# A change to a kernel

A Trainium2 kernel in Tile. Each change is traced through the code before it is run; then its result is given, and at the end why.

## The inputs

From the reference program:

~~~python
D_MODEL = 1024
BATCH = 1
SEQ = 512
DEPTH = 1
RET_HEADS = D_MODEL // 256
RET_QK_DIM = D_MODEL
RET_V_DIM = 2 * D_MODEL
RET_HEAD_QK = RET_QK_DIM // RET_HEADS
RET_HEAD_V = RET_V_DIM // RET_HEADS
RET_CHUNK = 128
ROPE_BASE = 10000.0
GN_EPS = 1e-5
CONV_DIM = D_MODEL
CONV_WIDTH = 31
LN_EPS = 1e-5
RMS_EPS = 1e-6
IN_SPLITS = (RET_QK_DIM, RET_QK_DIM, RET_V_DIM, RET_V_DIM, CONV_DIM, CONV_DIM, CONV_DIM, D_MODEL, D_MODEL)
IN_WIDTH = sum(IN_SPLITS)
MEM_LEN = 256
EPS = 1e-6
HEAD_DIM = 64
ATTN_WIDTH = D_MODEL // 2
ATTN_Q_HEADS = ATTN_WIDTH // HEAD_DIM
ATTN_KV_HEADS = 2
ATTN_REP = ATTN_Q_HEADS // ATTN_KV_HEADS
KV_WIDTH = ATTN_KV_HEADS * HEAD_DIM
WINDOW = 128
ATTN_BLOCK = 128
SGU_WIDTH = D_MODEL - ATTN_WIDTH
SGU_GROUP_DIM = 64
SGU_GROUPS = SGU_WIDTH // SGU_GROUP_DIM
SGU_CHUNK = 128
IN_WIDTH_2 = ATTN_WIDTH + 2 * KV_WIDTH + 2 * SGU_WIDTH
X_HEADS = 4
X_HEAD_DIM = D_MODEL // X_HEADS
N_GROUPS = 4
EXPERTS_PER_GROUP = 8
TOP_K = 2
MOE_BLOCK = 256
def setup_inputs(seed=0):
    out = dict(first_inputs(seed))
    for name, value in second_inputs(seed + 1).items():
        if name != "x":
            out[name + "_2"] = value
    return out
def setup_inputs(seed=0):
    import zlib
    import numpy as np
    out = dict(_drawn_inputs(seed))
    spreads = {}
    factors = {'conv_b': 4.25,
     'conv_ln_g': 4.19,
     'conv_ln_b': 8.0,
     'post_norm_g': 3.744,
     'q_norm_2': 2.953,
     'attn_sinks_2': 4.419,
     'sgu_norm_2': 4.14,
     'out_norm_sgu_2': 2.86,
     'norm_cross_2': 6.414,
     'norm_mem_2': 5.247,
     'cq_norm_2': 5.503,
     'ck_norm_2': 5.935,
     'norm_ffn_2': 8.0}
    for name, (base, spread) in spreads.items():
        noise = np.random.default_rng([zlib.crc32(name.encode()), seed]).standard_normal(out[name].shape)
        drawn = base * np.exp(spread * noise) if base else spread * noise
        out[name] = __import__('jax').numpy.asarray(drawn.astype(out[name].dtype))
    for name, factor in factors.items():
        out[name] = (out[name] * factor).astype(out[name].dtype)
    return out
~~~

## The kernel

This version passes the check below. Parts that the changes do not touch are left out, as marked.

~~~python
import math
from collections import deque
from contextlib import ExitStack
import numpy as np
import concourse.bass as bass
import concourse.tile as tile
from concourse import mybir
F32 = mybir.dt.float32
F32R = mybir.dt.float32r
I32 = mybir.dt.int32
BF16 = mybir.dt.bfloat16
U32 = mybir.dt.uint32
# ... lines 13 to 17 left out
T, D = 512, 1024
KT = D // 128
# ... lines 20 to 62 left out
def layouts(inp):
    d = {}
    d["ident"] = np.eye(128, dtype=np.float32)
# ... lines 66 to 68 left out
    d["sgwt"] = np.ascontiguousarray(np.asarray(inp["sgu_w_2"]).transpose(2, 0, 1))
    d["sgbt"] = np.ascontiguousarray(np.asarray(inp["sgu_b_2"]).T)
    d["rows"] = np.concatenate([np.asarray(inp[n]).reshape(-1) for n in R_SPEC])[None]
    d["gffn"] = np.ascontiguousarray(
        np.asarray(inp["norm_ffn_2"]).reshape(2, 128, 4).transpose(0, 2, 1).reshape(1, D))
    d["onorm"] = np.concatenate([np.asarray(inp["out_norm_attn_2"]), np.asarray(inp["out_norm_sgu_2"])])[None]
    d["wr"] = np.ascontiguousarray(np.concatenate(
        [np.asarray(inp["w_router_group_2"]), np.zeros((D, 4), np.float32)] + list(np.asarray(inp["w_router_expert_2"])), 1)
# ... lines 77 to 87 left out
def build(tc, I, out):
    nc = tc.nc
    V, A, G, PE = nc.vector, nc.scalar, nc.gpsimd, nc.tensor
    es = ExitStack()
    def pool(name, **kw):
        return tc.tile_pool(name=name, bufs=kw.pop("bufs", 1), reuse_waits="tile", **kw)
# ... lines 94 to 110 left out
    def mm(o, l, r, start, stop):
        PE.matmul(o, l, r, start=start, stop=stop)
    def mm3(o, ah, al, bh, bl, start, stop):
        mm(o, al, bh, start, False)
        mm(o, ah, bl, False, False)
        mm(o, ah, bh, False, stop)
# ... lines 117 to 124 left out
    def wload(parts, k0, nk=4):
        r = raws.next()
        c = 0
        for ap in parts:
# ... lines 129 to 138 left out
    def chunks(parts, kt):
        for k0 in range(0, kt, 4):
            r, n = wload(parts, k0)
            for s in range(2):
                yield k0 + 2 * s, *wsplit(r[:, 2 * s:2 * s + 2, :n], n, lo_engine[0]), n
    def proj_b(parts, xh, xl, kt, nbg=0, nbanks=4, between=()):
        b = [ps() for _ in range(nbanks)]
        between = dict(between)
        for k0, wh, wl, n in chunks(parts, kt):
# ... lines 148 to 156 left out
    def proj_a(parts, xh, xl, kt, nbg=0, tiles=NT):
        b = [ps() for _ in range(tiles)]
        for k0, wh, wl, n in chunks(parts, kt):
# ... lines 160 to 167 left out
    ident = cp.tile([128, 128], F32, name="ident")
    nc.scalar.dma_start(ident, I["ident"])
# ... lines 170 to 173 left out
    def rstd(o, ss, n, eps):
        V.tensor_scalar(o, ss, 1.0 / n, eps, OP.mult, OP.add)
        w = o.shape[1]
        G.tensor_tensor(o, o, mhalf[:, :w], op=OP.pow)
    def transpose(o, i):
        PE.transpose(o, i, ident[:i.shape[0], :i.shape[0]])
# ... lines 180 to 187 left out
    xscr = dp.tile([T, D], F32, name="xscr")
# ... lines 189 to 191 left out
    memt = zp.tile([128, 2, D], F32, name="memt")
    for m in range(2):
        nc.sync.dma_start(memt[:, m, :], I["mem_2"][0, m * 128:(m + 1) * 128, :])
    vec = cp.tile([128, V_N], F32, name="vec")
    nc.scalar.dma_start(vec, I["vec"])
# ... lines 197 to 199 left out
    junk = zp.tile([128, D], F32, name="junk")
# ... lines 201 to 219 left out
    def mem_scales():
        for m in range(2):
            A.activation(junk, memt[:, m, :], AF.Square, accum_out=ssm[:, m:m + 1])
        rstd(rsm, ssm, D, 1e-6)
        V.tensor_mul(rsm2, rsm, rsm)
    xt = zp.tile([128, NT, D], F32, name="xt")
    def x_load(m):
        nc.sync.dma_start(xt[:, m, :], I["x"][0, m * 128:(m + 1) * 128, :])
# ... lines 228 to 230 left out
    def ada_load(j, q):
        r = zp.tile([128, 4, 512], F32, name="adar", bufs=3)
        for i in range(2):
            c = i * D + j * 256
            nc.sync.dma_start(r[:, :, i * 256:i * 256 + 256],
                              I["w_ada"][0, q * 512:q * 512 + 512, c:c + 256].rearrange("(k p) n -> p k n", p=128))
# ... lines 237 to 242 left out
    def features(j):
        macc = zp.tile([128, 512], F32, name="macc", bufs=2)
        for q in range(2):
            if (j, q) not in adar:
                ada_next(1)
            r = adar.pop((j, q))
# ... lines 249 to 255 left out
        for i in range(4):
            mm(mo[:, i:i + 1], macc[:, i * 128:i * 128 + 128], onesf[:, :1], True, True)
# ... lines 258 to 277 left out
    def mem_proj(w):
# ... lines 279 to 291 left out
        for k0 in range(0, KT, 2):
            if k0 % 4 == 0:
                r = load(k0)
            if tb:
                mem_features(k0 // 2, tb.pop(0))
# ... lines 297 to 303 left out
    def key_norm(bk):
# ... lines 305 to 311 left out
        V.tensor_mul(by_tile(ss), by_tile(ss), rsm2.unsqueeze(2).to_broadcast([128, 2, 2]))
        rstd(rs, ss, 256, 1e-6)
        V.tensor_mul(by_tile(rs), by_tile(rs), rsm.unsqueeze(2).to_broadcast([128, 2, 2]))
        kns = []
        for m in range(2):
            kn = zp.tile([128, 2, 256], F32, name="kn", bufs=2)
            V.tensor_mul(kn, bk[m].rearrange("p (h d) -> p h d", h=2),
                         rs[:, 2 * m:2 * m + 2].unsqueeze(2).to_broadcast([128, 2, 256]))
            kns.append(kn)
        return kns
    def key_store(nb, kns):
# ... lines 323 to 332 left out
        G.dma_start(kscr[:, nb * 1024:nb * 1024 + 1024], kS.rearrange("p a b c -> p (a b c)"))
    def value_store(nb, bv):
        for m in range(2):
            vS = zp.tile([128, 512], F32, name="vS", bufs=2)
            A.activation(vS, bv[m], AF.Copy, scale=rsm[:, m:m + 1])
            G.dma_start(vscr[:, m * D + nb * 512:m * D + nb * 512 + 512], vS)
    ck, cv_ = I["w_ck_2"], I["w_cv_2"]
    EN = mybir.EngineType
    with tc.manual_schedule(engines={EN.PE, EN.DVE, EN.Activation}):
        bk = mem_proj(ck[:, :512])
        G.dma_start(cst, I["cst"])
# ... lines 344 to 352 left out
    rstd(rsx, ssx, D, 1e-6)
# ... lines 354 to 358 left out
    W = I["w_in"][0]
# ... lines 360 to 364 left out
    nc.sync.dma_start(pos, I["positions"].to_broadcast([128, T]))
# ... lines 366 to 379 left out
    nc.sync.dma_start(cw, I["cwt"])
# ... lines 381 to 388 left out
    def conv_half(hf):
# ... lines 390 to 394 left out
        for m in range(4):
# ... lines 396 to 399 left out
            st = {}
            def tap(j, k=k, ap=ap, st=st):
                if j == 0:
                    st["o"] = rp.tile([128, T], F32, name="cvo", bufs=2)
                    V.tensor_scalar(st["o"], ap[:, 0:T], cw[:, k, 0:1], vcol("conv_b", k), OP.mult, OP.add)
                else:
                    V.scalar_tensor_tensor(st["o"], ap[:, j:j + T], cw[:, k, j:j + 1], st["o"], op0=OP.mult, op1=OP.add)
                if j == 30:
                    if k == 0:
                        V.tensor_copy(csum, st["o"])
                    else:
                        V.tensor_add(csum, csum, st["o"])
                    G.dma_start(ascr[:, k, :], st["o"])
# ... lines 413 to 426 left out
    def ret_out(h, yH, yL, nbg):
        for nb in range(2):
            b = proj_b([I["w_ret_out"][0, h * 512:(h + 1) * 512, nb * 512:nb * 512 + 512]], yH, yL, 4, nbg)
# ... lines 430 to 438 left out
    for h in range(4):
        dec = rp.tile([128, T], F32, name="dec", bufs=1)
        G.dma_start(dec, I["dec"][h])
# ... lines 442 to 490 left out
        for it in range(NT):
# ... lines 492 to 495 left out
            st = sp.tile([128, 6], F32, name="bnst")
            V.bn_stats(st, b)
            mv = sp.tile([128, 2], F32, name="bnmv")
            V.bn_aggr(mv, st)
# ... lines 500 to 534 left out
    sgb = xp.tile([128, KT, T], F32, name="sgb")
    def gate_b(nb):
        b = proj_b(col(10240, nb), hH, hL, KT, 1)
        for m in range(4):
            A.activation(sgb[:, nb * 4 + m, :], b[m], AF.Sigmoid)
    gacc = xp.tile([128, D], F32, name="gacc")
    def ada_gate(k2):
        r = xp.tile([128, 2, D], F32, name="adg")
        G.dma_start(r, I["w_ada"][0, k2 * 256:k2 * 256 + 256, 2048:].rearrange("(k p) n -> p k n", p=128))
# ... lines 544 to 551 left out
    def gate_col():
        b = ps()
        for j in range(8):
            mm(b[:, j:j + 1], gacc[:, j * 128:j * 128 + 128], onesf[:, :1], True, True)
# ... lines 556 to 558 left out
    mm(mups, onesf, csum, True, True)
    gate_b(0)
    mu = xp.tile([128, T], F32, name="mu")
    V.tensor_scalar(mu, mups, 1.0 / D, None, OP.mult)
# ... lines 563 to 572 left out
    for m in range(NT):
        mm(b[:, m:m + 1], sqs[:, m * 128:m * 128 + 128], onesf[:, :1], True, True)
    rsl = sp.tile([128, 4], F32, name="rsl")
    rstd(rsl, b[:, :4], D, 1e-5)
    gate_b(1)
    b = ps()
    for m in range(NT):
        mm(b[:, m * 128:m * 128 + 128], rsl[:, m:m + 1].to_broadcast([128, 128]), ident, True, True)
# ... lines 581 to 597 left out
    for nb in range(2):
        b = proj_b([I["w_conv_out"][0, :, nb * 512:nb * 512 + 512]], cH, cL, KT)
        for m in range(4):
            k = nb * 4 + m
            V.tensor_mul(sgb[:, k, :], b[m], sgb[:, k, :])
            V.tensor_add(sgb[:, k, :], sgb[:, k, :], ya[:, k, :])
            split(gH[:, k, :], gL[:, k, :], sgb[:, k, :])
# ... lines 605 to 617 left out
    def alt(n, shape=(128, D)):
        two[n] += 1
        return lp.tile(list(shape), F32, name=f"{n}{two[n] % 2}")
    def gain(ap):
        g = alt("gain")
        G.dma_start(g, ap.to_broadcast([128, D]))
        return g
    def block(parts, kt=KT):
        return list(chunks(parts, kt))
    def tile_mm(ws, xh, xl, o):
        n = ws[0][3]
        kt = 2 * len(ws)
        for k0, wh, wl, _ in ws:
# ... lines 631 to 644 left out
    def norm_tile(x, g):
# ... lines 646 to 649 left out
        rstd(rs, ss, D, 1e-6)
        V.scalar_tensor_tensor(xs, x, rs, g, op0=OP.mult, op1=OP.mult)
        return xs
    gb = alt("gain")
    for nb in range(2):
        b = ps()
        for j in range(4):
            mm(b[:, j * 128:j * 128 + 128], gcol[:, nb * 4 + j:nb * 4 + j + 1].to_broadcast([128, 128]), ident, True, True)
        A.copy(gb[:, nb * 512:nb * 512 + 512], b)
    xr = [lp.tile([128, D], F32, name=f"xr{m}") for m in range(NT)]
    ssy = sp.tile([128, NT, 2], F32, name="ssy", bufs=1)
    g_mix = gain(I["norm_mix_2"].unsqueeze(0))
    xn, xT = [], []
    for nb in range(2):
        ws = block([I["w_out"][0, :, nb * 512:nb * 512 + 512]])
        s = slice(nb * 512, nb * 512 + 512)
        for m in range(NT):
            b = ps()
            tile_mm(ws, lambda k: gH[:, k, m * 128:m * 128 + 128], lambda k: gL[:, k, m * 128:m * 128 + 128], b)
            if nb == 1 and m > 1:
                xT.append(xtile(xn[m - 2]))
            A.copy(xr[m][:, s], b)
            A.activation(jk, b, AF.Square, accum_out=ssy[:, m, nb:nb + 1])
            if nb == 1:
                xi = lp.tile([128, D], F32, name=f"X{4 - m % 3}")
                G.dma_start(xi, I["x"][0, m * 128:(m + 1) * 128, :])
                s1 = sp.tile([128, 1], F32, name="ss1")
                V.tensor_add(s1, ssy[:, m, 0:1], ssy[:, m, 1:2])
                rs = sp.tile([128, 1], F32, name="rs1")
                rstd(rs, s1, D, 1e-6)
                V.scalar_tensor_tensor(xr[m], xr[m], rs, gb, op0=OP.mult, op1=OP.mult)
                V.tensor_add(xr[m], xr[m], xi)
                xn.append(norm_tile(xr[m], g_mix))
    p1.close()
    p5 = ExitStack()
    ap_ = p5.enter_context(pool("att"))
    pps.close()
    pps2 = ExitStack()
    pq = pps2.enter_context(pool("psum2", space=PSUM))
    def pmm():
        return pq.tile([128, 512], F32, name="pmm", bufs=3)
    def psc():
        return pq.tile([128, 512], F32, name="psc", bufs=2)
    def ptr():
        return pq.tile([128, 512], F32, name="ptr", bufs=2)
    def ppv():
        return pq.tile([128, 512], F32, name="ppv", bufs=1)
    psx[0] = ptr
    rows = ap_.tile([128, 904], F32, name="rows")
# ... lines 699 to 707 stand in the diff
    def bc(ap, n):
        return ap.unsqueeze(2).to_broadcast([128, ap.shape[1], n])
    W2 = I["w_in_2"]
    kT = ap_.tile([128, 2, 2, NT, 128], F32R, name="kT")
    vS = ap_.tile([128, NT, 128], F32, name="vS")
    r = raws.next().rearrange("p k n -> p (k n)").rearrange("p (k n) -> p k n", k=8)
    nc.sync.dma_start(r, W2[:, 512:768].rearrange("(k p) n -> p k n", p=128))
    wkv = []
    for s in range(2):
        w = [t.rearrange("p (k n) -> p k n", k=4) for t in wsp.next()]
        split(w[0], w[1], r[:, 4 * s:4 * s + 4, :], V)
        wkv.append(w)
    ws = block([W2[:, :512]])
    def xk(m):
        return (lambda k: xT[m][:, 0, k, :]), (lambda k: xT[m][:, 1, k, :])
    def head_norm(b, nh, g, o, perm):
        A.activation(jk[:, :nh * 64], b, AF.Square)
        ss = sp.tile([128, 8], F32, name="ss8")[:, :nh]
        V.tensor_reduce(ss, jk[:, :nh * 64].rearrange("p (h d) -> p h d", h=nh), AX.X, OP.add)
        rs = sp.tile([128, 8], F32, name="rs8")[:, :nh]
        rstd(rs, ss, 64, 1e-6)
        V.tensor_mul(o, b.rearrange("p (h d) -> p h d", h=nh), bc(rs, 64))
        V.tensor_mul(o, o, g[:, None, :].to_broadcast([128, nh, 64]))
    qb = []
    def kv_tile(m):
        b = psc() if m < 2 else pmm()
        for k in range(KT):
            w = wkv[k // 4]
            mm3(b[:, :256], xT[m][:, 0, k, :], xT[m][:, 1, k, :], w[0][:, k % 4], w[1][:, k % 4], k == 0, k == KT - 1)
        kn = ap_.tile([128, 2, 64], F32, name="kn", bufs=3)
        head_norm(b[:, :128], 2, kg, kn, False)
        A.copy(vS[:, m, :], b[:, 128:256])
        return kn
    def kv_keys(m, kn):
        bt = ptr()
        transpose(bt[:, :128], kn.rearrange("p h d -> p (h d)"))
        for s in range(2):
# ... lines 745 to 750 left out
    def q_mm(m):
        b = pmm()
        tile_mm(ws, *xk(m), b)
        return b
    def attend(m, b):
# ... lines 756 to 769 left out
        mask = cst[:, None, C_BAND + 256 - w:C_BAND + 256].to_broadcast([128, 2, w])
# ... lines 771 to 787 left out
        for j in range(4):
# ... lines 789 to 793 left out
                    transpose(bt[:, (s * nbk + q) * 128:(s * nbk + q) * 128 + 128], P[:, j, s, q * 128:q * 128 + 128])
            PT = ap_.tile([128, 512], F32, name="PT", bufs=1)
            if j % 2:
                V.tensor_copy(PT[:, :2 * w], bt[:, :2 * w])
            else:
                A.copy(PT[:, :2 * w], bt[:, :2 * w])
            for s in range(2):
                for q in range(nbk):
                    mm(bo[:, (s * 4 + j) * 64:(s * 4 + j) * 64 + 64],
                       PT[:, (s * nbk + q) * 128:(s * nbk + q) * 128 + 128],
                       vS[:, m0 + q, s * 64:s * 64 + 64], q == 0, q == nbk - 1)
        V.tensor_add(sm, sm, es_)
        V.reciprocal(sm, sm)
        t = ap_.tile([128, 8, 64], F32, name=f"at{m}")
        smh = sp.tile([128, 2, 4], F32, name="smh")
        V.tensor_copy(smh, sm.rearrange("p j s -> p s j"))
        V.tensor_mul(t, bo.rearrange("p (h d) -> p h d", h=8), bc(smh.rearrange("p s j -> p (s j)"), 64))
        at.append(t.rearrange("p h d -> p (h d)"))
    kns, qs = [], []
    def products(m):
        kns.append(kv_tile(m))
        qs.append(q_mm(m))
    products(0)
    products(1)
    for m in range(NT):
        if m < 2:
            xT.append(xtile(xn[m + 2]))
        kv_keys(m, kns[m])
        attend(m, qs[m])
        if m < 2:
            products(m + 2)
    ws = block([W2[:, 768:1280]])
    us = []
    for m in range(NT):
        b = pmm()
        tile_mm(ws, *xk(m), b)
        u = ap_.tile([128, 512], F32, name=f"u{m}")
        A.activation(u, b, AF.Gelu_apprx_tanh)
# ... lines 832 to 838 stand in the diff
        tile_mm(ws, *xk(m), b)
        vg = ap_.tile([128, 512], F32, name="qn")
        A.activation(vg, b, AF.Gelu_apprx_tanh)
        ss = sp.tile([128, 1], F32, name="ss1")
        A.activation(jk, vg, AF.Square, accum_out=ss)
        rs = sp.tile([128, 1], F32, name="rs1")
        rstd(rs, ss, 512, 1e-6)
        V.scalar_tensor_tensor(vg, vg, rs, sgn, op0=OP.mult, op1=OP.mult)
        bo = ppv()
        for g in range(8):
            mm(bo[:, g * 64:g * 64 + 64], sgw[:, g, :], vg[:, g * 64:g * 64 + 64], True, True)
        sg = ap_.tile([128, 8, 64], F32, name="qj")
        V.tensor_add(sg, bo.rearrange("p (g d) -> p g d", g=8), bc(sgb, 64))
        sg = sg.rearrange("p g d -> p (g d)")
        V.tensor_mul(sg, sg, us[m])
        ss = sp.tile([128, 2], F32, name="ss2")
        A.activation(jk, at[m], AF.Square, accum_out=ss[:, 0:1])
        A.activation(jk, sg, AF.Square, accum_out=ss[:, 1:2])
        rs = sp.tile([128, 2], F32, name="rs2")
        rstd(rs, ss, 512, 1e-6)
        xs = alt("xs")
        V.scalar_tensor_tensor(xs[:, :512], at[m], rs[:, 0:1], g_out[:, :512], op0=OP.mult, op1=OP.mult)
        V.scalar_tensor_tensor(xs[:, 512:], sg, rs[:, 1:2], g_out[:, 512:], op0=OP.mult, op1=OP.mult)
        mT.append(xtile(xs))
    def out_proj(w, xTs, nb, before=None, after=None):
        s = slice(nb * 512, nb * 512 + 512)
        ws = block([w[:, s]])
        for m in range(NT):
            b = pmm()
            tile_mm(ws, lambda k: xTs(m, 0, k), lambda k: xTs(m, 1, k), b)
            if before:
                before(m)
            V.tensor_add(xr[m][:, s], b, xr[m][:, s])
            if after:
                after(m)
    xn, xT = [], []
    g_crs = gain(I["norm_cross_2"].unsqueeze(0))
    mTs = lambda m, l, k: mT[m][:, l, k, :]
    out_proj(I["w_out_2"], mTs, 0)
    out_proj(I["w_out_2"], mTs, 1, lambda m: xT.append(xtile(xn[m - 2])) if m > 1 else None,
             lambda m: xn.append(norm_tile(xr[m], g_crs)))
    p5.close()
    p5 = ExitStack()
    ap_ = p5.enter_context(pool("crs"))
    p6 = ExitStack()
    op_ = p6.enter_context(pool("ot", side="right"))
    kT = ap_.tile([128, 4, 2, 256], F32, name="kT")
    nc.sync.dma_start(kT.rearrange("p h d m -> p (h d m)"), kscr)
# ... lines 887 to 893 stand in the diff
        for m in range(NT):
            b = pmm()
            tile_mm(ws, *xk(m), b)
            if nb == 0 and m < 2:
                xT.append(xtile(xn[m + 2]))
            ss = sp.tile([128, 2], F32, name="ss2")
            for h in range(2):
                A.activation(jk[:, :256], b[:, h * 256:h * 256 + 256], AF.Square, accum_out=ss[:, h:h + 1])
            rs = sp.tile([128, 2], F32, name="rs2")
            rstd(rs, ss, 256, 1e-6)
            qn = ap_.tile([128, 512], F32, name="qn", bufs=2)
            for h in range(2):
                s = slice(h * 256, h * 256 + 256)
                V.scalar_tensor_tensor(qn[:, s], b[:, s], rs[:, h:h + 1], cqg, op0=OP.mult, op1=OP.mult)
            bt = ptr()
            for j in range(4):
                transpose(bt[:, j * 128:j * 128 + 128], qn[:, j * 128:j * 128 + 128])
            qT = ap_.tile([128, 4, 128], F32, name="qT", bufs=2)
            A.copy(qT.rearrange("p j t -> p (j t)"), bt)
            bs = psc()
            for h in range(2):
                for dt in range(2):
                    mm(bs[:, h * 256:h * 256 + 256], qT[:, 2 * h + dt, :], kT[:, 2 * nb + h, dt, :], dt == 0, dt == 1)
            nm = sp.tile([128, 2], F32, name="nm2")
            V.tensor_reduce(nm, bs.rearrange("p (h t) -> p h t", h=2), AX.X, OP.max)
            V.tensor_scalar(nm, nm, -0.0625, None, OP.mult)
            P = ap_.tile([128, 2, 256], F32, name="P", bufs=2)
            sm = sp.tile([128, 2], F32, name="sm2")
            for h in range(2):
                A.activation(P[:, h], bs[:, h * 256:h * 256 + 256], AF.Exp, bias=nm[:, h:h + 1], scale=0.0625,
                             accum_out=sm[:, h:h + 1])
            V.reciprocal(sm, sm)
            for h in range(2):
                V.tensor_scalar(P[:, h], P[:, h], sm[:, h:h + 1], None, OP.mult)
            bt = ptr()
            for h in range(2):
                for q in range(2):
                    transpose(bt[:, (h * 2 + q) * 128:(h * 2 + q) * 128 + 128], P[:, h, q * 128:q * 128 + 128])
            PT = ap_.tile([128, 512], F32, name="PT", bufs=2)
            V.tensor_copy(PT, bt)
            bo = ppv()
            for h in range(2):
                for dt in range(2):
                    c = slice((2 * h + dt) * 128, (2 * h + dt) * 128 + 128)
                    f0 = (2 * nb + h) * 256 + dt * 128
                    for q in range(2):
                        mm(bo[:, c], vS[:, q, f0:f0 + 128], PT[:, (h * 2 + q) * 128:(h * 2 + q) * 128 + 128],
                           q == 0, q == 1)
            bb = bo.rearrange("p (k t) -> p k t", k=4)
            if nb == 0:
                o = op_.tile([128, 2, 4, 128], F32R, name=f"oT{m}")
            else:
                o = xslot([128, 2, 4, 128])
            oT.append(o)
            A.copy(o[:, 0], bb)
            V.tensor_sub(o[:, 1], bb, o[:, 0].bitcast(F32))
    p5.close()
    mp = es.enter_context(pool("moe"))
    pre = es.enter_context(pool("pre"))
    trib = mp.tile([128, 256], BF16, name="trib")
# ... lines 954 to 960 stand in the diff
    hm = []
    def mt_(name, *shape, dtype=F32):
        return mp.tile([128, *shape], dtype, name=name)
    def bcm(ap, n):
        return ap[:, None, :].to_broadcast([128, NT, n])
    lg = mt_("lg", NT, 40)
    v8 = mt_("v8", NT, 8)
    i8 = mt_("i8", NT, 8, dtype=U32)
    gi = mt_("gi", NT, 3)
    el = mt_("el", NT, 32)
    w8 = mt_("w8", NT, 8)
    j8 = mt_("j8", NT, 8, dtype=U32)
    o2 = mt_("o2", NT, 32)
    Mb = mt_("Mb", NT, 32, dtype=BF16)
    pre_ = mt_("pre", NT, 32, dtype=BF16)
    pm1 = mt_("pm1", NT, 32)
# ... lines 977 to 983 stand in the diff
    rb = []
    NE = 4
    iota64 = cst[:, None, C_IOTA:C_IOTA + 64].to_broadcast([128, NE, 64])
    def one_hot(o, m, places, E=V):
        ne = places.shape[1]
        E.tensor_tensor(o[:, m, :ne], iota64[:, :ne], bc(places, 64), OP.is_equal)
    def r_norm(m):
        x = xr[m]
        nc.scalar.dma_start(out[m * 128:m * 128 + 128, :], x)
        xs = alt("xs")
        ss = sp.tile([128, 1], F32, name="ss1")
        A.activation(xs, x, AF.Square, accum_out=ss)
        rt[m].update(xs=xs, ss=ss)
    def r_transpose(m):
        x = xr[m]
        h32 = mp.tile([128, KT, 128], F32, name="OH", bufs=2)
        for hf in range(2):
            b = ptr()
            for j in range(4):
                k = hf * 4 + j
                transpose(b[:, j * 128:j * 128 + 128], x[:, k * 128:k * 128 + 128])
            bb = b.rearrange("p (k t) -> p k t", k=4)
            A.copy(h32[:, hf * 4:hf * 4 + 4, :], bb)
        rt[m].update(h32=h32)
    def r_rstd(m):
        rt[m]["rs"] = sp.tile([128, 1], F32, name="rs1")
        rstd(rt[m]["rs"], rt[m]["ss"], D, 1e-6)
    def by_feature(ap):
        return ap.rearrange("t (c p k) -> t c k p", c=2, k=4)
    def tiles(ap):
        return ap.rearrange("t (c k p) -> t c k p", c=2, k=4)
    def r_scale(m):
        A.activation(tiles(rt[m]["xs"]), by_feature(xr[m]), AF.Copy, scale=rt[m]["rs"])
    def r_gain(m):
        V.tensor_mul(rt[m]["xs"], rt[m]["xs"], g_ffn)
        nc.scalar.dma_start(xscr[m * 128:m * 128 + 128, :], rt[m]["xs"])
    def r_high(m):
        h = xslot([128, 2, D])
# ... lines 1022 to 1025 left out
    def r_logits(m):
        b = rb[0][:, m * 40:m * 40 + 40]
        for k in range(KT):
            mm(b, rt[m]["h32"][:, k, :], wr[:, k, :], k == 0, k == KT - 1)
        rt[m].update(b=b)
    def r_choice(m):
# ... lines 1032 to 1045 left out
        elif m < NT - 1:
            V.tensor_add(pre_[:, m], pre_[:, m - 1], Mb[:, m])
    def r_place(m):
        b = rb[0][:, 160 + m * 32:192 + m * 32]
        if m:
            mm(b, trib[:, 128:], pre_[:, m - 1], True, False)
        mm(b, trib[:, :128], Mb[:, m], m == 0, True)
# ... lines 1053 to 1057 left out
    out_proj(I["w_co_2"], oTs, 0)
    ws = block([I["w_co_2"][:, 512:]])
# ... lines 1060 to 1067 left out
    for e in range(33):
        w1 = [("w1", e, c) for c in range(4)] if e < 32 else []
        w3 = [("w3", e, c) for c in range(4)] if e < 32 else []
        w2 = [("w2", e - 1, c) for c in range(4)] if e else []
        pieces += w1 + (w3 + w2 if e == 31 else w3[:2] + w2[:2] + w3[2:] + w2[2:])
    split_of, raw_of = {}, {}
    def piece_load(i):
        n, e, c = pieces[i]
        r = raws.next()
        w = I[n + "_2"][e]
        if n == "w2":
# ... lines 1079 to 1084 left out
            for j in range(2):
                raw_of[i + j] = r[:, j, :].rearrange("p (k n) -> p k n", k=2)
        else:
            nc.sync.dma_start(r, w[c * 256:c * 256 + 512, :].rearrange("(p k) n -> p k n", p=128))
            for j in range(2):
                raw_of[i + j] = r[:, 2 * j:2 * j + 2, :]
    def piece_hi(i):
        split_of[i] = [t.rearrange("p (k n) -> p k n", k=2) for t in wsp.next()]
        A.copy(split_of[i][0], raw_of[i])
    def piece_lo(i, E):
        E.tensor_sub(split_of[i][1], raw_of[i], split_of[i][0].bitcast(F32))
# ... lines 1096 to 1098 left out
    p8.enter_context(tc.manual_schedule(engines={EN.PE, EN.DVE, EN.Activation, EN.Pool}))
# ... lines 1100 to 1103 left out
    class Gather:
        def __init__(self, places, metas, gcol, ne, xget, OH=None):
            self.places, self.metas, self.gcol, self.ne, self.OH, self.k = places, metas, gcol, ne, OH, 0
            self.begun = deque()
            self.xg = [xget() for e in range(ne)]
        def start(self):
            if self.OH is None:
                self.OH = mp.tile([128, NT, NE, 64], F32R, name="OH", bufs=2)
                for m in range(NT):
                    one_hot(self.OH, m, self.places[:, m])
        def sums(self, b, k, tiles):
            w = self.ne * 64
            for l in range(2):
                for m in tiles:
                    mm(b[:, l * w:l * w + w], self.rows(k, l, m), self.OH[:, m, :self.ne], m == 0, m == NT - 1)
        def begin(self, k, bank):
            for l in range(2):
                for m in range(NT - 2):
                    if l == m == 0:
                        mm(bank, self.rows(k, l, m), self.OH[:, 0:NT + 1:NT].rearrange("p a e s -> p a (e s)"), True, False)
# ... lines 1124 to 1126 left out
        def rows(self, k, l, m):
            return hm[m][:, l, k * 128:k * 128 + 128]
        def more(self, bank, k, l, m, stop=False):
            mm(bank[:, l * 256:l * 256 + 256], self.rows(k, l, m), self.OH[:, m], False, stop)
        def step(self, n=1):
            ne, OH = self.ne, self.OH
            for k in range(self.k, self.k + n):
# ... lines 1134 to 1142 left out
                for e in range(ne):
                    o = self.xg[e][:, k, :].rearrange("p (l s) -> p l s", l=2)
# ... lines 1145 to 1149 left out
        def finish(self):
            ne, OH = self.ne, self.OH
            b = pget("pg")
            for e in range(ne):
                for m in range(NT):
                    mm(b[:64, e * 64:e * 64 + 34], OH[:, m, e, :].bitcast(F32), self.metas[:, m], m == 0, m == NT - 1)
            bb = b[:64, :ne * 64].rearrange("p (e c) -> p e c", e=ne)
            mg = mp.tile([128, NE], F32, name="mg", bufs=2)
# ... lines 1158 to 1160 left out
            ix = mp.tile([64, NE], F32, name="ix", bufs=2)
# ... lines 1162 to 1164 left out
            ii = mp.tile([64, NE], I32, name="ii", bufs=2)
# ... lines 1166 to 1170 left out
    def group(g, OH=None):
        return Gather(pm1[:, :, g * NE:g * NE + NE], meta, 2 + g * NE, NE, xgs.next, OH)
    def co(m, b, part):
        for k0, wh, wl, _ in ws[2 * part:2 * part + 2]:
# ... lines 1175 to 1224 left out
    OH0 = mp.tile([128, NT + 1, NE, 64], F32R, name="OH", bufs=2)
    V.memset(OH0[:, NT].bitcast(F32), 0.0)
    for m in range(2):
        r_place2(m)
        one_hot(OH0, m, pm1[:, m, :NE])
# ... lines 1230 to 1242 left out
    one_hot(OH0, 2, pm1[:, 2, :NE])
# ... lines 1244 to 1253 left out
    one_hot(OH0, 3, pm1[:, 3, :NE])
# ... lines 1255 to 1269 left out
        V.scalar_tensor_tensor(gs, ge, 1.0, gs, op0=OP.add, op1=OP.mult)
# ... lines 1271 to 1275 left out
        V.tensor_mul(el, el, bc(gs, 32))
        V.tensor_mul(o2, o2, bc(ge, 32))
        V.tensor_add(meta[:, :, 2:], el, o2)
    dat = mt_("dat", NT, 2, 2)
    pqv = mt_("pqv", NT, 2)
    pen = mt_("pen", NT, 2)
    pi = mt_("pi", NT, 2, dtype=I32)
    tg = mt_("tg", 32)
    ti = mt_("ti", 32, dtype=I32)
    def places():
        w32 = late_[:, 384:].rearrange("p (m e) -> p m e", m=NT)
        V.tensor_sub(el, Mb, o2)
        for c, o in enumerate((el, o2)):
            V.tensor_mul(w32, o, pm1)
            V.tensor_reduce(pqv[:, :, c], w32, AX.X, OP.add)
        V.tensor_scalar(pen, pqv, float(CAP), float(1 << 20), OP.is_gt, OP.mult)
        V.tensor_scalar(pqv, pqv, 32.0, -32.0, OP.mult, OP.add)
        V.tensor_add(pqv, pqv, gi[:, :, :2])
        V.tensor_add(pqv, pqv, pen)
        V.tensor_copy(pi, pqv)
    def table():
        for c, o in enumerate((gs, ge)):
            V.tensor_scalar(dat[:, :, c, 0], meta[:, :, 0], 1.0, None, OP.add)
            V.tensor_copy(dat[:, :, c, 1], o)
        for c in range(2):
            for m in range(NT):
                G.indirect_dma_start(out=slots[m], out_offset=bass.IndirectOffsetOnAxis(ap=pi[:, m, c:c + 1], axis=0),
                                     in_=dat[:, m, c, :], in_offset=None, bounds_check=CAP * 32 - 1, oob_is_err=False)
    def table_back():
        for m in range(NT):
            G.dma_start(rows[:64, 1, m * CAP:m * CAP + CAP], slots[m].rearrange("(s e) v -> s (e v)", e=32))
    def table_sum():
        t = rows[:64, 1, 512:512 + CAP]
        V.tensor_reduce(t, rows[:64, 1, :NT * CAP].rearrange("p (m v) -> p v m", m=NT), AX.X, OP.add)
        t = t.rearrange("p (e v) -> p e v", v=2)
        for l in range(2):
            V.tensor_copy(tg[l * 64:l * 64 + 64], t[:, :, 1])
        u = rows[:64, 1, 640:672]
# ... lines 1314 to 1319 stand in the diff
            mm(b, x[:, k, :], w[1][:, j, :], k == 0, False)
            mm(b, x[:, k, :], w[0][:, j, :], False, k == KT - 1)
    def up_whole(b, x, k0, w):
        for j in range(2):
            k = k0 + j
# ... lines 1325 to 1335 stand in the diff
            mm(b[:, c:c + 64], aS[:, q, f // 2 * 256 + f % 2:f // 2 * 256 + 256:2], cst[:, C_RR:C_RR + 64], True, True)
    def hidden(b):
        t = mp.tile([128, 256], F32, name="hs", bufs=2)
        A.activation(t, b[:, :256], AF.Silu)
        V.tensor_mul(t, t, b[:, 256:])
        hd = mp.tile([128, 4, 128], F32R, name="hd", bufs=2)
        t = t.rearrange("p (f s) -> p f s", f=4)
        split(hd[:, :, :64], hd[:, :, 64:], t)
        return hd
    def combine(yb, gate, idx, y=None):
        if y is None:
            y = lp.tile([128, D], F32, name="xs0")
        for q in range(2):
            c = slice(q * 512, q * 512 + 512)
            A.activation(y[:64, c], yb[q][:64], AF.Copy, scale=gate[:64])
            V.scalar_tensor_tensor(y[:64, c], yb[q][64:], gate[64:], y[:64, c], op0=OP.mult, op1=OP.add)
        G.indirect_dma_start(out=out, out_offset=bass.IndirectOffsetOnAxis(ap=idx[:, :1], axis=0),
                             in_=y[:64, :], in_offset=None, bounds_check=T - 1, oob_is_err=False,
                             compute_op=OP.add)
    p6 = ExitStack()
    pre2 = p6.enter_context(pool("pre2", side="right"))
    for n in ("q0", "q1"):
        raws.add((pre2, n, RAW, F32))
    raws.add((lp, "X0", RAW, F32))
    g0.step(4)
    st = [{} for e in range(32)]
    late = {}
    def after(i, d, f):
        late.setdefault(i + d, []).append(f)
    def prepare(i):
        if i % 2 == 0:
            if raws.i == 8 and len(raws.slots) == 8:
                for j in (1, 2, 3):
                    raws.add((lp, f"X{j}", RAW, F32))
            if raws.i == 11 and len(raws.slots) == 11:
                p6.close()
                raws.slots, raws.i = raws.slots[:5] + raws.slots[7:], 0
                xp2 = p6.enter_context(pool("xg2", side="right"))
                k = wsp.i % len(wsp.slots)
                wsp.slots, wsp.i = wsp.slots[k:] + wsp.slots[:k], 0
                wsp_add((xp2, "wh7"), (xp2, "wl7"))
                wsp.slots = wsp.slots[-1:] + wsp.slots[:-1]
            piece_load(i)
        if not whole(i):
            piece_hi(i)
            piece_lo(i, V)
    def s_copy1(e):
        st[e]["aS"] = lp.tile([128, 2, 512], F32, name="gain0")
        A.copy(st[e]["aS"][:, 0], st[e]["w1"])
    def s_add1(e):
        st[e]["b"] = pget("ph")
        add_parts(st[e]["b"], st[e]["aS"], 0)
    def s_copy3(e):
        A.copy(st[e]["aS"][:, 1], st[e]["w3"])
    def s_add3(e):
        add_parts(st[e]["b"], st[e]["aS"], 1)
    def s_hidden(e):
        st[e]["hd"] = hidden(st[e]["b"])
    def s_combine(e):
        y = xgs.next().rearrange("p k t -> p (k t)").bitcast(F32) if e == 31 else None
        if e < NE:
            gate, ids = g0.mg[:, e:e + 1], g0.ii[:, e:e + 1]
        else:
            gate, ids = tg[:, e:e + 1], ti[:64, e:e + 1]
        combine(st[e]["y"], gate, ids, y)
# ... lines 1401 to 1418 stand in the diff
    late_ = lp.tile([128, 512], F32, name="jk")
    cnt, exb = late_[:32, :128], late_[:32, 128:256]
    npre = mp.tile([128, 33], F32, name="npre")
    nblk = mp.tile([128, 1], I32, name="nblk")
    def blocks():
        b = pget("pg")
        for m in range(NT):
            mm(b[:32, :128], Mb[:, m], trib[:, 128:], m == 0, m == NT - 1)
        V.tensor_copy(cnt, b[:32, :128])
        V.tensor_scalar(exb, cnt, float(CAP), None, OP.is_gt)
        for j in range(2, T // CAP):
            V.scalar_tensor_tensor(exb, cnt, float(j * CAP), exb, op0=OP.is_gt, op1=OP.add)
    def blocks_before():
        b = pget("pg")
        mm(b[:, :33], exb, cst[:32, C_TRI:C_TRI + 33], True, True)
        V.tensor_copy(npre, b[:, :33])
        V.tensor_copy(nblk, npre[:, 32:33])
    done = 6
    for i, (n, e, c) in enumerate(pieces):
        look = 5 if i < 8 else 4 if i < len(pieces) - 10 else 3
        while done < len(pieces) and done < i + look:
            prepare(done)
            done += 1
        g = g0
        s_ = st[e]
        if e < NE:
            s_["xg"] = g.xg[e]
        if i in (1, 2):
            g.step(2)
        if i == 3:
            places()
# ... lines 1450 to 1461 stand in the diff
                s_[n] = pget("pa")
            if whole(i):
                up_whole(s_[n], s_["xg"], 2 * c, raw_of[i])
            else:
                up(s_[n], s_["xg"], 2 * c, split_of.pop(i))
# ... lines 1467 to 1474 stand in the diff
                after(i, 2, lambda e=e: s_add1(e))
            elif n == "w3":
                d = (1, 2, 3) if e < 31 else (0, 1, 3)
                after(i, d[0], lambda e=e: s_copy3(e))
                after(i, d[1], lambda e=e: s_add3(e))
                after(i, d[2], lambda e=e: s_hidden(e))
            else:
                after(i, 1 if e < 31 else 0, lambda e=e: s_combine(e))
        if n == "w3" and e == 1 and c == 3:
            after(i, 1, blocks)
            after(i, 5, blocks_before)
        if n == "w1" and e < 32:
# ... lines 1487 to 1493 stand in the diff
    p8.close()
    jt = mp.tile([128, 1], F32, name="jt")
    V.memset(jt, 0.0)
    blk = mp.tile([128, 4], F32, name="cur")
    curi = mp.tile([128, 1], I32, name="curi")
    sel = mp.tile([128, 32], F32, name="sel")
    sl2 = mp.tile([128, 32], F32, name="sl2")
    pl = mp.tile([128, NT, 1], F32, name="pl")
    mt2 = mp.tile([128, NT, 34], F32, name="mt2")
    t32 = late_[:, 256:384].rearrange("p (m e) -> p m e", m=NT)
    V.tensor_copy(mt2, meta)
    _, (nv,) = nc.values_load_multi_w_load_instructions(nblk[0:1, 0:1], min_val=0, max_val=T * 2 // CAP)
    with tc.For_i(0, nv, 1):
        V.tensor_scalar(sel, npre[:, :32], jt, None, OP.is_le)
        V.tensor_scalar(sl2, npre[:, 1:33], jt, None, OP.is_gt)
        V.tensor_mul(sel, sel, sl2)
        V.tensor_mul(sl2, sel, iota32)
        V.tensor_reduce(blk[:, 0:1], sl2, AX.X, OP.add)
        V.tensor_mul(sl2, sel, npre[:, :32])
        V.tensor_reduce(blk[:, 1:2], sl2, AX.X, OP.add)
        V.tensor_sub(blk[:, 2:3], jt, blk[:, 1:2])
        V.tensor_scalar(blk[:, 2:3], blk[:, 2:3], float(CAP), float(CAP), OP.mult, OP.add)
        V.tensor_copy(curi, blk[:, 0:1])
        V.tensor_mul(t32, pm1, bcm(sel, 32))
        V.tensor_reduce(pl[:, :, 0], t32, AX.X, OP.add)
        V.tensor_scalar(pl[:, :, 0], pl[:, :, 0], blk[:, 2:3], None, OP.subtract)
        V.tensor_mul(t32, meta[:, :, 2:], bcm(sel, 32))
        V.tensor_reduce(mt2[:, :, 2], t32, AX.X, OP.add)
        V.tensor_scalar(jt, jt, 1.0, None, OP.add)
        ev = nc.sync.value_load(curi[0:1, 0:1], min_val=0, max_val=31)
        ga = Gather(pl, mt2, 2, 1, xgs.next)
# ... lines 1525 to 1531 stand in the diff
        for q, w in enumerate((w1, w3)):
            a = pget("pa")
            for k0 in (0, 4):
                r = raws.next()
                nc.sync.dma_start(r, w[k0 * 128:k0 * 128 + 512, :].rearrange("(p k) n -> p k n", p=128))
                for j in (0, 2):
                    up(a, ga.xg[0], k0 + j, wsplit(r[:, j:j + 2, :]))
            A.copy(aS[:, q], a)
            add_parts(b, aS, q)
        hd = hidden(b)
        yb = [pget("py") for _ in range(2)]
        for f in (0, 2):
            r = raws.next().rearrange("p (k a) b -> p k (a b)", k=2)
            nc.sync.dma_start(r, w2[f * 128:f * 128 + 256, :].rearrange("(p k) n -> p k n", p=128))
            for j in range(2):
                down(yb, hd, f + j, wsplit(r[:, j, :].rearrange("p (k n) -> p k n", k=2)))
        combine(yb, ga.mg[:, 0:1], ga.ii[:, 0:1])
    p6.close(); pps2.close(); p4.close(); es.close()
_INS = ["x", "positions", "w_ada", "w_in", "w_ret_out", "w_conv_out", "w_out", "mem_2", "norm_mix_2", "w_in_2",
        "w_out_2", "norm_cross_2", "w_cq_2", "w_ck_2", "w_cv_2", "w_co_2", "w1_2", "w3_2", "w2_2"]
def kernel(**inputs):
    import concourse.bacc as _bacc
    from concourse.bass_utils import run_bass_kernel_spmd as _run
    nc = _bacc.Bacc("TRN2", target_bir_lowering=False, num_devices=1)
    data = {name: np.ascontiguousarray(inputs[name]) for name in _INS}
    data.update(layouts(inputs))
    data["cst"], data["dec"] = const_tables()
    arrays, args = {}, {}
    for name, a in data.items():
        arrays[f"in_{name}_dram"] = a
        args[name] = nc.dram_tensor(f"in_{name}_dram", a.shape, mybir.dt.from_np(a.dtype), kind="ExternalInput").ap()
    out = nc.dram_tensor("out_0_dram", (T + CAP, D), F32, kind="ExternalOutput").ap()
    with tile.TileContext(nc) as tc:
        build(tc, args, out)
    r = _run(nc, [arrays], core_ids=[0])
    return r.results[0]["out_0_dram"][:T].reshape(1, T, D)
~~~

## The check

Each version is built for the chip and then run in the instruction-level simulator with its race detector on. The run must end, and the outputs must be finite and agree with the reference within bounds. A version can fail by a data race, a semaphore race, a deadlock, NaN or inf, wrong values, a read of memory that it has not written, or a refusal by the build. The simulator fills memory that was never written with NaN and refuses most reads of bytes that still belong to an earlier tile. Tile gives a tile its slot at its first write; tiles of one tag take their slots in the order in which the code first writes them, while other ready work may be reordered; a deadlock over slots is found when the kernel is built.

## Change 1, to the kernel above

~~~diff
--- before.py
+++ after.py
@@ -699,9 +699,9 @@
     G.dma_start(rows, I["rows"].to_broadcast([128, 904]))
     qg, kg, sink, sgn = rows[:, :64], rows[:, 64:128], rows[:, 128:136], rows[:, 136:648]
     sgb = ap_.tile([128, 8], F32, name="sgb")
-    G.dma_start(sgb, I["sgbt"])
+    nc.sync.dma_start(sgb, I["sgbt"])
     sgw = ap_.tile([128, 8, 128], F32, name="sgw")
-    G.dma_start(sgw, I["sgwt"])
+    nc.sync.dma_start(sgw, I["sgwt"])
     for j in range(4):
         js = slice(2 * j, 2 * j + 2)
         G.tensor_mul(sgw[:, js], sgw[:, js], cst[:, None, C_SGU:C_SGU + 128].to_broadcast([128, 2, 128]))
@@ -832,7 +832,7 @@
         us.append(u)
     ws = block([W2[:, 1280:1792]])
     g_out = alt("gain")
-    G.dma_start(g_out, I["onorm"].to_broadcast([128, D]))
+    nc.sync.dma_start(g_out, I["onorm"].to_broadcast([128, D]))
     mT = []
     for m in range(NT):
         b = pmm()
@@ -887,7 +887,7 @@
     vS = ap_.tile([128, 2, D], F32, name="vS")
     nc.sync.dma_start(vS.rearrange("p a b -> p (a b)"), vscr)
     cqg = ap_.tile([128, 256], F32, name="cqg")
-    G.dma_start(cqg, I["rows"][:, 648:].to_broadcast([128, 256]))
+    nc.sync.dma_start(cqg, I["rows"][:, 648:].to_broadcast([128, 256]))
     oT = []
     for nb in range(2):
         ws = block([I["w_cq_2"][:, nb * 512:nb * 512 + 512]])
@@ -954,7 +954,7 @@
     V.tensor_copy(trib[:, :128], cst[:, C_TRI:C_TRI + 128])
     V.tensor_copy(trib[:, 128:], onesf)
     wr = alt("gain", (128, KT, 40))
-    G.dma_start(wr, I["wr"])
+    nc.sync.dma_start(wr, I["wr"])
     for k in range(KT):
         V.tensor_scalar(wr[:, k, :], wr[:, k, :], vcol("norm_ffn_2", k), None, OP.mult)
     iota32 = cst[:, C_E32:C_E32 + 32]
@@ -977,7 +977,7 @@
     g_ffn = gain(I["gffn"])
     zero = alt("xs")
     V.memset(zero[:64], 0.0)
-    G.dma_start(out[T:T + 64, :], zero[:64])
+    nc.sync.dma_start(out[T:T + 64, :], zero[:64])
     for m in range(NT):
         nc.sync.dma_start(slots[m].rearrange("(p s) v -> p (s v)", p=64), zero[:64, :CAP])
     rt = [{} for m in range(NT)]
@@ -1314,6 +1314,7 @@
         V.tensor_scalar(u, t[:, :, 0], 0.0, float(1 << 20), OP.is_equal, OP.mult)
         V.scalar_tensor_tensor(u, t[:, :, 0], 1.0, u, op0=OP.subtract, op1=OP.add)
         V.tensor_copy(ti[:64], u)
+        V.tensor_copy(ti[64:, :31], u[:, 1:])
     def up(b, x, k0, w):
         for j in range(2):
             k = k0 + j
@@ -1325,11 +1326,15 @@
             mm(b, x[:, k, :].bitcast(F32), w[:, j, :], k == 0, k == KT - 1)
     def whole(i):
         n, e, c = pieces[i]
-        return n == "w1" and (c == 2 or e == 0 and c == 3)
+        return n == "w1" and (c == 2 or e == 0 and c == 3) or n == "w2" and e == 31 and c > 1
     def down(yb, hd, f, w):
         for q in range(2):
             mm(yb[q], hd[:, f], w[1][:, q, :], f == 0, False)
             mm(yb[q], hd[:, f], w[0][:, q, :], False, f == 3)
+    def down_whole(yb, hd, fs, ws):
+        for q in range(2):
+            for f, w in zip(fs, ws):
+                mm(yb[q], hd[:, f].bitcast(F32), w[:, q, :], False, f == 3)
     def add_parts(b, aS, q):
         for f in range(4):
             c = (q * 4 + f) * 64
@@ -1401,18 +1406,18 @@
     def fetch(o, ids):
         G.indirect_dma_start(out=o, out_offset=None, in_=xscr, in_offset=bass.IndirectOffsetOnAxis(ap=ids, axis=0),
                              bounds_check=T - 1, oob_is_err=False)
-    def turn(x):
+    def turn(x, p):
         b = pget("pg")
         for k in range(KT):
-            transpose(b[:, k * 64:k * 64 + 64], x[:, k * 128:k * 128 + 128])
+            PE.transpose(b[:, k * 64:k * 64 + 64], x[p:p + 64, k * 128:k * 128 + 128], ident[p:p + 64, p:p + 64])
         return b.rearrange("p (k s) -> p k s", k=KT)
     def parts(b, xg):
         A.copy(xg[:, :, :64], b)
         V.tensor_sub(xg[:, :, 64:], b, xg[:, :, :64].bitcast(F32))
     def s_fetch(e):
-        fetch(rows[:64, e % 2], ti[:64, e:e + 1])
+        fetch(rows[:, e // 2 % 2], ti[:, e:e + 1])
     def s_turn(e):
-        st[e]["xb"] = turn(rows[:64, e % 2])
+        st[e]["xb"] = turn(rows[:, e // 2 % 2], e % 2 * 64)
     def s_parts(e):
         st[e]["xg"] = xgs.next()
         parts(st[e]["xb"], st[e]["xg"])
@@ -1450,12 +1455,12 @@
             gates()
         if i == 4:
             rows = lp.tile([128, 2, D], F32, name="X4")
-            G.memset(rows[:64], 0.0)
+            G.memset(rows, 0.0)
             table()
         if i == 11:
             g.finish()
             table_back()
-        if i == 18:
+        if i == 26:
             table_sum()
         if n != "w2":
             if c == 0:
@@ -1467,8 +1472,12 @@
         else:
             if c == 0:
                 s_["y"] = [pget("pg" if e == 31 else "py") for _ in range(2)]
-            down(s_["y"], s_["hd"], c, split_of.pop(i))
-        raw_of.pop(i)
+            if not whole(i):
+                down(s_["y"], s_["hd"], c, split_of.pop(i))
+            elif c == 3:
+                down_whole(s_["y"], s_["hd"], (2, 3), (raw_of[i - 1], raw_of[i]))
+        if not (n == "w2" and e == 31 and c == 2):
+            raw_of.pop(i)
         if c == 3:
             if n == "w1":
                 after(i, 1, lambda e=e: s_copy1(e))
@@ -1487,7 +1496,7 @@
             if c == 1 and NE <= e + 1 < 32:
                 after(i, 0, lambda e=e: s_turn(e + 1))
                 after(i, 1, lambda e=e: s_parts(e + 1))
-            if c == 3 and NE <= e + 2 < 32:
+            if c == 3 and e % 2 == 0 and NE <= e + 2 < 32:
                 after(i, 0, lambda e=e: s_fetch(e + 2))
         for f in late.pop(i, ()):
             f()
@@ -1525,7 +1534,7 @@
         ga.start()
         ga.finish()
         fetch(rows[:64, 0], ga.ii[:, 0:1])
-        parts(turn(rows[:64, 0]), ga.xg[0])
+        parts(turn(rows[:, 0], 0), ga.xg[0])
         w1, w3, w2 = (I[n][bass.ds(ev, 1)].rearrange("o k n -> (o k) n") for n in ("w1_2", "w3_2", "w2_2"))
         aS = lp.tile([128, 2, 512], F32, name="gain0")
         b = pget("ph")
~~~

### Trace

1. Hunks in order.
 - `sgb`, `sgw`, `g_out`, `cqg`, `wr` and the store `out[T:T + 64, :]` move from `G.dma_start` to `nc.sync.dma_start`. Shapes and tiles are unchanged.
 - `table_sum` gains `V.tensor_copy(ti[64:, :31], u[:, 1:])`, which writes partitions 64..127 of `ti`.
 - `whole` now also accepts w2 of expert 31 with c = 2 and 3. A new `down_whole` serves them.
 - `turn(x, p)` transposes partitions p..p+63 into a "pg" bank.
 - `s_fetch` gathers 128 rows into `rows[:, e // 2 % 2]`. `s_turn` picks the half `e % 2 * 64`.
 - The memset covers all 128 partitions of `rows`.
 - `table_sum()` moves from i == 18 to i == 26.
 - The w2 branch and `raw_of.pop` become conditional.
 - The fetch trigger now also needs `e % 2 == 0`.
 - The overflow loop calls `turn(rows[:, 0], 0)`.

2. Moved DMAs. All are plain fp32 copies with no cast and no accumulate, so the sync queue may issue them. Readers of `sgw` (`G.tensor_mul`), `g_out`, `cqg` and `wr` are on other engines and depend on the tile, so the automatic semaphore orders them. Does the `out[T:T + 64]` store now race with a later accumulate on the Pool queue? `combine` writes `out` with `bounds_check=T - 1`, so it writes rows 0..511, while the store writes 512..575. These rows are disjoint.

3. New copy in `table_sum`. `u = rows[:64, 1, 640:672]` is [64, 32], `u[:, 1:]` is [64, 31], and `ti[64:, :31]` is [64, 31], so the shapes agree. There is one SBUF input, starting at partition 0, and the output starts at partition 64. No two-input quadrant rule applies. Column 31 of the upper half stays unwritten. Is it read? Fetches use even e up to 30, reading upper column 30 = `u[:, 31]`. `s_combine` reads `ti[:64, ...]` only. This is closed by the even trigger.

4. Pairing. Fetch(4) fills `rows[:, 0]`: experts 4 (lower half) and 5 (upper half). `s_turn(4)` uses 4 // 2 % 2 = 0, p = 0, and `s_turn(5)` uses plane 0, p = 64. Fetch(6) fills plane 1, and turns 6 and 7 use plane 1. Fetch(30) fills plane 15 % 2 = 1, and turns 30 and 31 read it. Fetch(8), triggered at expert 6's w1 c = 3, overwrites plane 0 after turn(5) at expert 4's w1 c = 1. The pairing is consistent.

5. `turn` with p = 64: `x[64:128, k*128:...]` is [64, 128] and `ident[64:128, 64:128]` is the 64 × 64 identity. Both start at partition 64, and the output is [128, 64] at columns k*64. Eight of them fill 512 fp32 columns, one 2 KiB bank. All eight use the same rows of the array, so no two row tiles meet within this bank.

6. `down_whole`. With e = 32 in the list loop, w1 and w3 are empty, so the last four pieces are w2 of expert 31, c = 0..3. c = 0 and 1 go through `down`, and the start flag is set at f == 0. c = 2 skips computation and keeps `raw_of`. c = 3 calls `down_whole` with f = 2 and 3, start False, stop at f == 3. `raw_of[i - 1]` and `raw_of[i]` come from one even-index load, so they share one slot that still lives. `hd` columns 0..63 are the high part and 64..127 the low part, both times full fp32 weights; `combine` adds the two halves. The value is sound. `prepare` skips the split for these pieces, so no `split_of` entry is missed.

7. Moved `table_sum`. Piece numbers by hand: expert loop e = 0 gives w1 (4), w3 (4) and empty w2, so i = 0..7. e = 1 gives w1 8..11, w3 12, 13, w2 14, 15, w3 16, 17, w2 18, 19. e = 2 gives w1 20..23, w3 24, 25, w2 26, 27, w3 28, 29, w2 30, 31. The initial value of `pieces` is in lines left out. A count from zero fits `look = 5 if i < 8` and `g.finish()` at 11, the last w1 of expert 1. A nonempty prefix would repeat weights already fully covered by the 33 trips.

8. When is the first fetch traced? It sits under `if n == "w1" and e < 32:` with `c == 3 and e % 2 == 0 and NE <= e + 2 < 32`. For e = 0, 2 ≥ NE = 4 is false. For e = 2, 4 ≤ 4 holds, at i = 23, and `after(i, 0, ...)` puts it into `late[23]`, popped in that same trip by `for f in late.pop(i, ()): f()`. So `fetch(rows[:, 0], ti[:, 4:5])` is traced at i = 23.

9. Who has written `ti` by then? `ti = mt_("ti", 32, dtype=I32)` only names the tile. The writes are `V.tensor_copy(ti[:64], u)` and the new copy, both inside `table_sum`. `Gather.finish` uses its own `ii`. `table_sum()` now runs at i == 26, three trips after the fetch; formerly it ran at 18, five trips ahead of the fetch. Could scheduling put the write ahead? Dependencies follow trace order, so the later write counts as write-after-read on `ti`; it cannot supply the earlier read. Pool and DVE are moreover under `manual_schedule`. Thus the gather for experts 4 and 5 takes its 128 indices from a tile with no earlier write and, since slots come at the first write, with no proper slot.

10. Does anything else hide this? `bounds_check=T - 1, oob_is_err=False` only skips bad indices after they are read; the read of `ti[:, 4:5]` itself still happens. The next fetch, fetch(6), is at expert 4's w1 c = 3, i = 47, after 26, and is properly fed. `rows[:64, 1]`, used for the table until 26, is not touched by the fetch of plane 0 at 23, so that plane has no conflict.

11. Weighing. The DMA moves, the half-partition transpose and the whole fp32 down products close. The certain fault, on every schedule, is the index read at i = 23 before `ti` receives anything at i = 26. If that read were somehow tolerated, experts 4 and 5 would get wrong rows, but the unwritten read comes first. Whether the builder objects before simulation is not shown; either way it is a read of unwritten memory. The forecast is failure by a read of never-written memory.

Verdict before the run: it reads memory that it has not written, or goes out of bounds (chance of passing: 4 in 100).

### Result

The version read memory that it had not written, or went out of bounds.

~~~text
RuntimeError: Attempt to read data for sbuf tensor ti_8607 (id: 1056) accessed memory that's potentially conflicting with
  - vS_7364 (line 887, 
~~~

## Trying a fix

Step 9 found it: `fetch(4)` at i = 23 reads `ti`, whose writes wait for i = 26. The message names `ti_8607`; its bytes conflict with `vS_7364`, whose line is 887; the rest is cut. `table_sum()` must precede 23; i = 22 keeps most of the delay.

~~~diff
--- before.py
+++ after.py
@@ -1461,5 +1461,5 @@
             g.finish()
             table_back()
-        if i == 26:
+        if i == 22:
             table_sum()
         if n != "w2":
~~~

Both copies into `ti` then come one trip before the first fetch, and columns 0 to 30 are full on all 128 partitions. The table scratch in plane 1 stays free until i = 47. The earlier order on VectorE still lies later than the old 18, so no new deadlock is likely. The paired gathers, half transposes and whole fp32 products have not yet run to the end and may hide another fault. Chance of passing: 88 in 100.

The patched version passed the check.

The run confirms that filling `ti` at i = 22, before the gather at 23, lets the check pass; the patched version was not run on a chip. It cures the fault. "keeps most of the delay" is false: from 18 to 26 is eight trips, and 22 keeps four, half. Nothing else is given up. Another place is the fetch: expert 4 is turned at 33 and expert 5 at 45, so by the code their fetch could follow 26; that was not run. Hunks are not proven singly.

## Why change 1 failed

The rule that decides is that dependencies follow code order: outside a `tile_critical` body and a run-time loop such as `For_i`, a write traced after a read cannot feed it. What refuses such a read is stated in the check's description, on never-written memory and on bytes of an earlier tile. Before the change, 18 coming before 23 protected these lines.

A chip would be harmed (not run): by the code, experts 4 and 5 would gather by stale bits.

The trace in hindsight. Steps 8 and 9 decided it, and their counts hold on recounting, as does the next fetch at 47. Step 9's "no proper slot" is loose: the message shows that the read had an address, but one whose bytes conflict with an earlier tile, `vS`. Step 7 rests on the left-out start of `pieces` and argues for zero from its fit. The first result settles step 11's doubt whether the builder objects first: the error is a refused read of data. No second fault showed in the patched version.

To carry over. When a change moves the step that fills a tile, such as an index table, or the step that reads it, find the trip of the first read (here from the piece list) and check that the fill it needs is traced before it.
